# A change to a kernel

A Trainium2 kernel in raw Bass. Each change is traced through the code before it is run; then its result is given, and at the end why.

## The inputs

From the reference program:

~~~python
D_MODEL = 2048
BATCH = 1
SEQ = 512
DEPTH = 1
SB_HEADS = 8
SB_HEAD_DIM = 128
SB_WIDTH = SB_HEADS * SB_HEAD_DIM
SB_BLOCK = 128
HG_HEADS = 8
HG_KEY_DIM = 128
HG_VAL_DIM = 128
HG_K_WIDTH = HG_HEADS * HG_KEY_DIM
HG_V_WIDTH = HG_HEADS * HG_VAL_DIM
HG_CHUNK = 64
IN_COLS = 3 * SB_WIDTH + 2 * HG_K_WIDTH + 2 * HG_V_WIDTH + 2 * D_MODEL
D_FF = 5632
CONV_WIDTH = 3
EPS = 1e-6
kernel_name = "hybrid_stickbreaking_hgrn2_convffn"
_drawn_inputs = setup_inputs
def setup_inputs(seed: int = 0) -> dict:
    key = jax.random.key(seed)
    ks = jax.random.split(key, 16)
    f32 = jnp.float32
    nrm = lambda k, shape, s: jax.random.normal(k, shape, f32) * s
    return {
        "x": nrm(ks[0], (BATCH, SEQ, D_MODEL), 1.0),
        "g_mix": 1.0 + nrm(ks[1], (DEPTH, D_MODEL), 0.02),
        "w_in": nrm(ks[2], (DEPTH, D_MODEL, IN_COLS), D_MODEL ** -0.5),
        "g_q": 1.0 + nrm(ks[3], (DEPTH, SB_HEAD_DIM), 0.02),
        "g_k": 1.0 + nrm(ks[4], (DEPTH, SB_HEAD_DIM), 0.02),
        "lb_logits": nrm(ks[5], (DEPTH + 1, HG_K_WIDTH), 0.5),
        "g_hg_out": 1.0 + nrm(ks[6], (DEPTH, HG_VAL_DIM), 0.02),
        "p_a": nrm(ks[7], (DEPTH, SB_WIDTH, D_MODEL), SB_WIDTH ** -0.5),
        "p_b": nrm(ks[8], (DEPTH, HG_V_WIDTH, D_MODEL), HG_V_WIDTH ** -0.5),
        "w_o": nrm(ks[9], (DEPTH, D_MODEL, D_MODEL), D_MODEL ** -0.5),
        "g_ffn": 1.0 + nrm(ks[10], (DEPTH, D_MODEL), 0.02),
        "w_up": nrm(ks[11], (DEPTH, D_MODEL, 2 * D_FF), D_MODEL ** -0.5),
        "conv_w": nrm(ks[12], (DEPTH, CONV_WIDTH, 2 * D_FF), CONV_WIDTH ** -0.5),
        "conv_b": nrm(ks[13], (DEPTH, 2 * D_FF), 0.02),
        "w_down": nrm(ks[14], (DEPTH, D_FF, D_MODEL), D_FF ** -0.5),
    }
def setup_inputs(seed=0):
    import zlib
    import numpy as np
    out = dict(_drawn_inputs(seed))
    spreads = {}
    factors = {'g_mix': 4.102,
     'g_q': 28.393,
     'g_k': 26.674,
     'lb_logits': 2.908,
     'g_hg_out': 8.0,
     'g_ffn': 13.263,
     'conv_b': 13.085}
    for name, (base, spread) in spreads.items():
        noise = np.random.default_rng([zlib.crc32(name.encode()), seed]).standard_normal(out[name].shape)
        drawn = base * np.exp(spread * noise) if base else spread * noise
        out[name] = __import__('jax').numpy.asarray(drawn.astype(out[name].dtype))
    for name, factor in factors.items():
        out[name] = (out[name] * factor).astype(out[name].dtype)
    return out
~~~

## The kernel

This version passes the check below. Parts that the changes do not touch are left out, as marked.

~~~python
import numpy as np
import concourse.bass as bass
from concourse import mybir
F32 = mybir.dt.float32
F32R = mybir.dt.float32r
I32 = mybir.dt.int32
ALU = mybir.AluOpType
ACT = mybir.ActivationFunctionType
P = 128
SEQ = 512
DM = 2048
KT = DM // P
# ... lines 13 to 18 left out
UK = 8
UC = UK * P
WSLOTS = 4
LEAD = 2
NB = SEQ // P
# ... lines 24 to 26 left out
HEAD_UNITS = 14
HEAD_TILES = 7
HEADS_PER_BODY = 2
BODY1 = HEADS_PER_BODY * HEAD_UNITS
UNITS1 = HEADS * HEAD_UNITS
# ... lines 32 to 84 left out
DOWNS = sorted((d, c) for t in TABLE if t[0] == "down" for c, d, _, _, last in t[1] if last)
# ... lines 86 to 92 left out
TILES_G = HEADS * HEAD_TILES
# ... lines 94 to 105 left out
class Steps:
    def __init__(self, eng, sem):
        self.eng, self.sem, self.base, self.n = eng, sem, 0, 0
    def did(self, ins):
        ins.then_inc(self.sem, 1)
        self.n += 1
    def wait(self, back=0):
        self.eng.wait_ge(self.sem, self.base + (self.n - back))
def build_program(nc, x_t, wstream, wgates, wslots, wfirst, params, out_t):
# ... lines 115 to 117 left out
    T = SEQ * 4
    def sb(name, cols, at, dt=F32):
        return nc.alloc_sbuf_tensor_at(name, [P, cols], dt, offset=base + at)
    w_raw = [sb(f"w_raw{j}", UC, 8 * UC * j) for j in range(WSLOTS)]
    w_lo = [sb(f"w_lo{j}", UC, 8 * UC * j, F32R) for j in range(WSLOTS)]
    w_hi = [sb(f"w_hi{j}", UC, 8 * UC * j + 4 * UC, F32R) for j in range(WSLOTS)]
# ... lines 124 to 126 left out
    assert 4 * WC * (RAWS + 2 * PLACES) <= 8 * WSLOTS * UC
    R1 = 12 * WSLOTS * UC
# ... lines 129 to 154 left out
    S = sb("S", NB * SEQ, at)
    cq = sb("cq", 6 * P, at + NB * T)
    kc = sb("kc", SEQ, at + NB * T + 4 * 6 * P)
    pre = sb("pre", SEQ, at + NB * T + 4 * 6 * P + T)
# ... lines 159 to 161 left out
    qn, kn, v_in, v_tok = (sb(n, SEQ, tile[j]) for j, n in enumerate(("qn", "kn", "v_in", "v_tok")))
    sq, ms, rs, tmp, r_tok, og = (sb(n, SEQ, tile[4 + j]) for j, n in
                                  enumerate(("sq", "ms", "rs", "tmp", "r_tok", "og")))
# ... lines 165 to 229 left out
    bank = [nc.alloc_psum_tensor(f"bank{j}", [P, SEQ], F32) for j in range(8)]
    Z = bank[2:6]
    misc_a, misc_b = bank[6], bank[7]
    BANKS2, BANKS3 = [4, 5, 6, 7], [6, 7]
    sem = nc.alloc_semaphore
    w_in_slot = [sem(f"w_in_slot{j}") for j in range(WSLOTS)]
    g_raw_in = [sem(f"g_raw_in{j}") for j in range(RAWS)]
    w_hi_ready, w_ready = sem("w_hi_ready"), sem("w_ready")
    unit_done = sem("unit_done")
    tile_out = sem("tile_out")
# ... lines 240 to 287 left out
    act_step, dve_step = sem("act_step"), sem("dve_step")
# ... lines 289 to 323 left out
        _, at_, width = KINDS[t - 1]
# ... lines 325 to 332 left out
    def gate_unit(k):
        return WSLOTS + START_P + KP * (k + 1)
# ... lines 335 to 338 left out
    with nc.Block() as block:
        @block.sync
        def _(sp_):
            def load_unit(n, slot):
                sp_.dma_start(w_raw[slot][:, :], wstream[n, :, :]
                              if isinstance(n, int) else wstream[bass.ds(n, 1), :, :]
                              .rearrange("o p c -> (o p) c")).then_inc(w_in_slot[slot], 16)
# ... lines 346 to 355 left out
            for e, (k0, k1) in enumerate(XS):
                sp_.dma_start(x_in[:, k0 * SEQ:k1 * SEQ], x_t[:, k0 * SEQ:k1 * SEQ]).then_inc(x_arrived[e], 16)
# ... lines 358 to 363 left out
                if k1 == UK:
                    load_half(2, 0)
                if k1 == UK + 2:
# ... lines 367 to 369 left out
            with sp_.Fori(1, START_P // WSLOTS) as r:
                for slot in range(WSLOTS):
                    sp_.wait_ge(unit_done, r * WSLOTS + (slot + 1))
                    load_unit(r * WSLOTS + slot, slot)
            for lane in range(LANES):
                sp_.wait_ge(sums_step[3][lane], 16 * (NGATE // LANES))
            for j in range(PAIR_SLOTS):
                raw = j % RAWS
                if j < RAWS:
                    sp_.wait_ge(unit_done, WSLOTS + START_P - (3, 3, 2)[j])
# ... lines 380 to 385 left out
            for slot in range(WSLOTS):
                if slot == 0:
                    sp_.wait_ge(w_ready, START2 - 1)
                else:
                    sp_.wait_ge(w_ready, START2)
                    sp_.wait_ge(unit_done, START2 + slot + 1)
                load_unit(START_P + slot, slot)
            with sp_.Fori(START2 // WSLOTS + 1, START4 // WSLOTS) as r:
                for slot in range(WSLOTS):
                    sp_.wait_ge(unit_done, r * WSLOTS + (slot + 1))
                    load_unit(r * WSLOTS + (slot - PAIR_SLOTS), slot)
            for lane in range(LANES):
                sp_.wait_ge(sums_step[3][lane], 16 * ((NGATE + NPRE) // LANES))
            for n in range(NPRE):
                if n < RING:
                    sp_.wait_ge(unit_done, WSLOTS + START4 - WSLOTS + min(n, WSLOTS - 1) + 1)
# ... lines 402 to 424 left out
        def _(pool):
            n = 0
            def step(ins):
# ... lines 428 to 431 left out
            step(pool.memset(ones[:, :], 1.0))
            step(pool.memset(nones[:, :], -1.0))
            step(pool.memset(nmask[:, :], MASKED))
            step(pool.affine_select(out=ident[:, :], in_=ones[:, :], compare_op=ALU.is_equal, fill=0.0,
                                    base=0, pattern=[[-1, P]], channel_multiplier=1))
            step(pool.affine_select(out=ntri[:, :], in_=nones[:, :], compare_op=ALU.is_ge, fill=0.0,
                                    base=0, pattern=[[-1, P]], channel_multiplier=1))
            step(pool.affine_select(out=nmask[:, :], in_=nmask[:, :], compare_op=ALU.is_ge, fill=0.0,
                                    base=0, pattern=[[-1, P]], channel_multiplier=1))
            step(pool.affine_select(out=lmask[:, 0:64], in_=ones[:, 0:64], compare_op=ALU.is_equal, fill=0.0,
                                    base=0, pattern=[[-2, 64]], channel_multiplier=1))
            for s, m in enumerate(SUB):
                for t, at_, width in KINDS:
# ... lines 445 to 447 left out
                    step(pool.affine_select(out=mv, in_=ov, compare_op=ALU.is_ge, fill=0.0, base=0,
                                            pattern=[[-4 * m, g], [-m, left], [0, m]], channel_multiplier=1))
                    step(pool.affine_select(out=mv, in_=mv, compare_op=ALU.is_ge, fill=0.0, base=m - 1,
# ... lines 451 to 471 left out
            for turn in range(batches + 3):
                if turn < HEADS:
                    pool.wait_ge(unit_done, WSLOTS + turn * HEAD_UNITS + 10)
# ... lines 475 to 482 left out
            for g in range(GATES):
                if g == GATES - 2:
                    for j in range(2):
                        pool.wait_ge(gate_stored[j], 16 * 2)
                    pool.wait_ge(unit_done, gate_unit(GATE_PAIRS - 1) - 1)
                    for j in range(2):
                        load_gates(j, j)
                pool.wait_ge(tile_out, 2 + TILES_G + g + 1)
# ... lines 491 to 500 left out
            with pool.Fori(0, KT // 2 - 1) as r:
                for j in range(2):
                    pool.wait_ge(tile_out, r * 2 + (2 + TILES3 + j + 1))
                    pool.dma_start(cols(out_t, r * 2 + j), hb[j][:, :]).then_inc(h_stored[j], 16)
                    pool.dma_start(xr[j][:, :], cols(x_t, r * 2 + (j + 2))).then_inc(xr_in[j], 16)
            for j in range(2):
                c = KT - 2 + j
                pool.wait_ge(tile_out, 2 + TILES3 + c + 1)
# ... lines 509 to 526 left out
        def _(act):
            steps = Steps(act, act_step)
            def split_hi(n, slot, arrived):
                act.wait_ge(w_in_slot[slot], arrived)
                act.wait_ge(unit_done, n + 1)
                act.activation(w_hi[slot][:, :], w_raw[slot][:, :], ACT.Copy).then_inc(w_hi_ready, 1)
            def split_ahead(start, i, body, p):
                q = p + LEAD
                before = PAIR_SLOTS if start >= START_P else 0
                if isinstance(i, int):
                    n = start + i * body + q
                    if WSLOTS + 1 < n < START4:
                        split_hi(n, n % WSLOTS, 16 * ((n - before) // WSLOTS + 1))
                else:
                    assert start % WSLOTS == 0 and body % WSLOTS == 0
                    split_hi(i * body + (start + q), q % WSLOTS,
                             i * (16 * body // WSLOTS) + 16 * ((start + q - before) // WSLOTS + 1))
# ... lines 544 to 556 left out
            for k in range(KT):
                for e, (k0, _) in enumerate(XS):
                    if k == k0:
# ... lines 560 to 584 left out
            def inv_sqrt_start(ready, value, done):
                act.wait_ge(ready, value)
                steps.did(act.activation(rs[:, :], ms[:, :], ACT.Ln))
                steps.wait()
                act.activation(rs[:, :], rs[:, :], ACT.Exp, scale=-0.5).then_inc(done, 1)
            def squares_of(x):
                steps.did(act.activation(sq[:, :], x, ACT.Square))
                steps.wait()
                act.activation(sq_hi[:, :], sq[:, :], ACT.Copy).then_inc(sq_hi_ready, 1)
            def head_steps(i, hh, p):
                def per(a, b):
                    return i * (HEADS_PER_BODY * a) + (hh * a + b)
                def tile_ready(t):
                    act.wait_ge(tile_out, per(HEAD_TILES, 2 + t + 1))
                late = int(i == hh == 0)
# ... lines 600 to 611 left out
                if p == (5 if late else 1):
                    tile_ready(0)
                    squares_of(qn[:, :])
# ... lines 615 to 623 left out
                if p == 6 + 3 * late:
# ... lines 625 to 628 left out
                    steps.wait()
                    steps.did(act.activation(za[:, :], za[:, :], ACT.Exp, scale=-1.0))
                    steps.wait()
# ... lines 632 to 639 left out
                if p == 9 + 3 * late:
# ... lines 641 to 647 left out
                    act.activation(pre[:, :], pre[:, :], ACT.Sigmoid).then_inc(sig_ready, 1)
                    tile_ready(4)
                    act.activation(rs[:, :], qn[:, :], ACT.Sigmoid).then_inc(sig_ready, 1)
# ... lines 651 to 681 left out
            def phase1_body(i):
                for hh in range(HEADS_PER_BODY):
                    for p in range(HEAD_UNITS):
                        split_ahead(0, i, BODY1, hh * HEAD_UNITS + p)
                        if not i == hh == 0:
                            head_steps(i, hh - 1, HEAD_UNITS + p)
                        head_steps(i, hh, p)
            for i in range(HEADS // HEADS_PER_BODY):
                phase1_body(i)
            def gate_hi(j):
# ... lines 692 to 695 left out
                act.wait_ge(unit_done, WSLOTS + START_P + ((-1, 0, 0)[j] if j < PLACES else j - PLACES + 1))
                act.activation(g_hi[j % PLACES][:, :], g_raw[j % RAWS][:, :], ACT.Copy).then_inc(w_hi_ready, 1)
            def gate_p1(k):
                act.wait_ge(unit_done, gate_unit(k))
                if k > 0:
                    act.wait_ge(tile_out, 2 + TILES_G + GATE_TILES + 2 * k)
                act.activation(gg_sum[:, 0:HALF], bank[gate_bank(k)][:, 0:HALF], ACT.Copy).then_inc(gp1_ready, 1)
# ... lines 703 to 706 left out
            def y_high(c):
                if c == 0:
                    steps.wait()
                if c == 2:
                    act.wait_ge(yb_ready, HEADS)
                act.wait_ge(unit_done, gate_unit(GATE_PAIRS - 2) + c + 1)
                act.activation(y_hi[:, c * YC:(c + 1) * YC], y_raw[:, c * YC:(c + 1) * YC],
                               ACT.Copy).then_inc(y_hi_ready, 1)
            for u in range(2 * GATE_TILES):
# ... lines 716 to 721 left out
                head_steps(HEADS // HEADS_PER_BODY, -1, HEAD_UNITS + u)
# ... lines 723 to 752 left out
            def tile3(c):
                i = c // 2
                act.wait_ge(tile_out, 2 + TILES3 + c + 1)
# ... lines 756 to 783 left out
            act.wait_ge(unit_done, WSLOTS + START4 - 2)
# ... lines 785 to 790 left out
            def p1_copy(n, f):
# ... lines 792 to 798 left out
                act.activation(g_sum[:, 0:HALF], bank[b0][:, 0:HALF], ACT.Copy).then_inc(p1_ready, 1)
# ... lines 800 to 815 left out
            def take_down(n, d, slots_done):
# ... lines 817 to 821 left out
                act.activation(stage_of(d)[0][:, :], bank[GROUP + d % GROUP][:, :], ACT.Copy).then_inc(down_out, 1)
            act.sem_inc(down_out, GROUP)
            def position(n):
# ... lines 825 to 832 left out
                if at_ == 2:
                    act.wait_ge(unit_done, WSLOTS + START4)
# ... lines 835 to 876 left out
                if f == FT - 1:
# ... lines 878 to 886 left out
                    if q > CYCLE:
                        for c, d, _, _, last in TABLE[n - 1][1]:
                            if last and d < len(DOWNS) - LAST:
# ... lines 890 to 893 left out
        def _(dve):
            steps = Steps(dve, dve_step)
            def split_lo(n, slot):
                dve.wait_ge(w_hi_ready, n + 1)
                dve.tensor_tensor(w_lo[slot][:, :], w_raw[slot][:, :], w_hi[slot][:, :].bitcast(F32),
                                  ALU.subtract).then_inc(w_ready, 1)
            def split_ahead(start, i, body, p):
                q = p + LEAD
                if isinstance(i, int):
                    n = start + i * body + q
                    if WSLOTS + 1 < n < START4:
                        split_lo(n, n % WSLOTS)
                else:
                    split_lo(i * body + (start + q), q % WSLOTS)
            dve.sem_inc(tile_out, 2)
# ... lines 909 to 936 left out
            steps.wait()
# ... lines 938 to 952 left out
            steps.wait()
            steps.did(dve.tensor_tensor(x_sq[:, 0:XC], x_sq[:, 0:XC], x_sq[:, 2 * XC:3 * XC], ALU.add))
            steps.wait()
            steps.did(dve.tensor_tensor(x_sq[:, 0:XC // 2], x_sq[:, 0:XC // 2], x_sq[:, XC // 2:XC], ALU.add))
            steps.wait()
# ... lines 958 to 960 left out
            steps.wait()
            steps.did(dve.reciprocal(lb[:, 3 * HEADS:4 * HEADS], lb[:, 2 * HEADS:3 * HEADS]))
            steps.wait()
            steps.did(dve.tensor_tensor(lb[:, 0:HEADS], lb[:, 0:HEADS], lb[:, 3 * HEADS:4 * HEADS], ALU.mult))
            steps.wait()
# ... lines 966 to 969 left out
            def newton(st, out):
                st.did(dve.tensor_tensor(tmp[:, :], rs[:, :], rs[:, :], ALU.mult))
                st.wait()
                st.did(dve.tensor_tensor(tmp[:, :], tmp[:, :], ms[:, :], ALU.mult))
                st.wait()
                st.did(dve.tensor_scalar(tmp[:, :], tmp[:, :], -0.5, 1.5, ALU.mult, ALU.add))
                st.wait()
                st.did(dve.tensor_tensor(out, tmp[:, :], rs[:, :], ALU.mult))
                st.wait()
# ... lines 979 to 985 left out
            def neighbours():
                X = halves(xl[:, 2 * STAGE4:2 * STAGE4 + SEQ], 1)
                F_, G_, Q, K = (halves(t, 1) for t in (pre, suf, qn, kn))
                steps.did(dve.tensor_copy(G_[:, :, 0, :], F_[:, :, 1, :]))
                steps.did(dve.tensor_tensor(X[:, :, 1, :], Q[:, :, 1, :], F_[:, :, 1, :], ALU.mult))
                steps.wait()
# ... lines 992 to 994 left out
                steps.wait()
# ... lines 996 to 999 left out
            def stage4(s):
# ... lines 1001 to 1006 left out
                F_, Q = (t[:, :].rearrange("p (b g f) -> p b g f", b=NB, g=g) for t in (pre, qn))
# ... lines 1008 to 1012 left out
                steps.wait()
                steps.did(dve.tensor_tensor(two[:, :, :, 1, :], one[:, :, :, 2, :], full(2), ALU.mult))
                steps.did(dve.tensor_tensor(two[:, :, :, 0, :], one[:, :, :, 1, :], full(1), ALU.mult))
                steps.wait(1)
                steps.did(dve.tensor_tensor(three_[:, :, :, 0, :], two[:, :, :, 1, :], full(1), ALU.mult))
                decay(suf, m, 0, pre, 1)
                steps.wait()
                decay(pre, m, 1, pre, 0)
                steps.wait()
                decay(suf, 2 * m, 0, pre, 1)
                steps.wait()
                decay(pre, 2 * m, 1, pre, 0)
                steps.wait()
            def select(rnd):
                def put(dst, mask_, data, last):
                    ins = dve.copy_predicated(dst, mask_, data)
                    if last:
                        ins.then_inc(sel_ready, 1)
                    else:
                        steps.did(ins)
                        steps.wait()
                        dve.memset(wait_cell[:, :], 0.0)
                for s in ROUND[rnd]:
                    g = P // (4 * SUB[s])
                    for half in range(2):
                        for t, o, w in KINDS:
                            bk = stage_bank(s, 2 * half)[:, 0:2 * VC4].rearrange("p (b c) -> p b c", b=2)
                            put(sub_columns(s, t, half),
                                stage_mask(s, t).rearrange("p (g f) -> p g f", g=g).bitcast(I32)
                                .unsqueeze(1).broadcast_to((P, 2, g, w // g)),
                                bk[:, :, o:o + w].rearrange("p b (g f) -> p b g f", g=g),
                                rnd == 1 and half == 1 and t == KINDS[-1][0])
                if rnd == 0:
                    put(diagonal(1), lmask[:, 0:64].rearrange("p (j r) -> p j r", r=1).bitcast(I32)
                        .unsqueeze(1).broadcast_to((P, NB, 64, 1)),
                        misc_b[:, 0:256].rearrange("p (b j r) -> p b j r", b=NB, r=1), True)
# ... lines 1049 to 1055 stand in the diff
                    dve.wait_ge(unit_done, per(HEAD_UNITS, WSLOTS + (4 if late and t < 2 else 2 * t + 2)))
                    b = t if late and t < 4 else (hh * HEAD_TILES + t) % 2
                    dve.tensor_tensor(out, bank[b][:, :], r_tok[:, :], ALU.mult).then_inc(tile_out, 1)
                def normed(k, x, gain):
                    dve.wait_ge(rs_ready, nth(k))
                    newton(steps, tmp[:, :])
                    return dve.scalar_tensor_tensor(out=x, in0=x, scalar=gain, in1=tmp[:, :],
                                                    op0=ALU.mult, op1=ALU.mult)
                def values_lo(k):
                    dve.wait_ge(vt_ready, per(2, k))
                    dve.tensor_tensor(v_lo2[:, :], v_tok[:, 0:2 * P], v_hi2[:, :].bitcast(F32),
                                      ALU.subtract).then_inc(v_lo_ready, 1)
                def rows_lo(high, k):
                    dve.wait_ge(high, per(1, 1))
                    for b in range(2):
                        ins = dve.tensor_tensor(S_lo[:, ROW[b]:ROW[b + 1]], S[:, b * SEQ + b * P:(b + 1) * SEQ],
                                                S_hi[:, ROW[b]:ROW[b + 1]].bitcast(F32), ALU.subtract)
                    ins.then_inc(S_lo_ready, 1)
                def squares_lo(k):
                    dve.wait_ge(sq_hi_ready, nth(k))
                    dve.tensor_tensor(sq_lo[:, :], sq[:, :], sq_hi[:, :].bitcast(F32),
                                      ALU.subtract).then_inc(sq_ready, 1)
                late = int(i == hh == 0)
                def nth(which):
                    if which == "out":
                        return per(3, 3 if i == HEADS // HEADS_PER_BODY else 5)
                    return per(3, int(which == "k")) + late
                if late and p == 4:
                    token_mean(1, misc_b)
# ... lines 1085 to 1091 stand in the diff
                    if late:
                        take(2, v_in[:, :])
                if p == 3 and not late:
                    take(1, kn[:, :])
                    squares_lo("k")
                    normed("q", qn[:, :], gq_s[:, :]).then_inc(qk_ready, 1)
                if p in SUMSQ[late]:
                    k = SUMSQ[late][p]
                    if k == "k" and late:
                        squares_lo("k")
                        normed("q", qn[:, :], gq_s[:, :]).then_inc(qk_ready, 1)
                    dve.wait_ge(ssq_done, nth(k))
                    mean_square(misc_a, P, ms_ready)
                if late and p == 8:
                    take(3, pre[:, :])
                if p == (8 if late else 5):
                    normed("k", kn[:, :], col(par, P_GK)).then_inc(qk_ready, 1)
                    if not late:
                        take(2, v_in[:, :])
                if p == 6 + 3 * late:
                    dve.wait_ge(z_done, per(1, 1))
                    for b in range(NB):
                        ins = dve.tensor_tensor(Z[b][:, b * P:(b + 1) * P], Z[b][:, b * P:(b + 1) * P],
                                                mask[:, :], ALU.add)
                    ins.then_inc(z_masked, 1)
                if p == 7 + 3 * late:
                    if not late:
                        take(3, pre[:, :])
                    dve.wait_ge(log1p_ready, per(1, 1))
                    for b in range(NB):
                        ins = dve.scalar_tensor_tensor(out=sp[:, ROW[b]:ROW[b + 1]], in0=Z[b][:, b * P:SEQ],
# ... lines 1123 to 1138 left out
                if p == 9 + late:
                    values_lo(1)
                    take(4, qn[:, :])
                    dve.memset(suf[:, :], 1.0)
                if p == 10 + 2 * late:
                    rows_lo(prob_ready, 1)
                    dve.wait_ge(sig_ready, per(3, 1))
                    steps.did(dve.tensor_scalar(pre[:, :], pre[:, :], col(lb, per(1, HEADS)),
                                                col(lb, per(1, 0)), ALU.mult, ALU.add))
                    dve.wait_ge(sig_ready, per(3, 2))
                    dve.tensor_tensor(qn[:, :], qn[:, :], rs[:, :], ALU.mult).then_inc(silu_done, 1)
                    steps.wait()
                    steps.did(dve.tensor_scalar(kn[:, :], pre[:, :], -1.0, 1.0, ALU.mult, ALU.add))
                    steps.wait()
                    dve.wait_ge(silu_done, per(2, 1))
                if p == 11 + late:
                    take(5, v_in[:, :])
                    dve.tensor_tensor(prod[:, 0:SEQ], qn[:, :], kn[:, :], ALU.mult).then_inc(prod_ready, 1)
                    neighbours()
                    stage4(0)
                if p == 12 + late:
                    dve.wait_ge(prod_hi_ready, per(1, 1))
                    dve.tensor_tensor(prod_lo[:, :], prod[:, :], prod_hi[:, :].bitcast(F32),
                                      ALU.subtract).then_inc(prod_lo_ready, 1)
                    stage4(1)
                    dve.sem_inc(xl_ready, 1)
                if p == 13 + late:
                    values_lo(2)
                    take(6, og[:, :])
                    stage4(2)
# ... lines 1169 to 1177 stand in the diff
                                                pre[:, 3 * P - 1:3 * P], None, ALU.mult))
                    steps.did(dve.tensor_scalar(cq[:, P:2 * P], cq[:, 3 * P:4 * P],
                                                pre[:, 2 * P - 1:2 * P], None, ALU.mult))
                    steps.wait()
                    dve.tensor_scalar(cq[:, 2 * P:3 * P], cq[:, 4 * P:5 * P],
                                      pre[:, 2 * P - 1:2 * P], None, ALU.mult).then_inc(xl_ready, 1)
                if p == 15:
                    dve.wait_ge(mix_done, per(2, 1))
                    dve.wait_ge(lev_done, per(2, 1))
                    dve.memset(wait_cell[:, :], 0.0)
                    select_diagonal()
                if p == 15 + late:
                    dve.wait_ge(diagonal_taken, per(1, 1))
                    dve.memset(wait_cell[:, :], 0.0)
                    select(0)
                if p == 17 + late:
                    dve.wait_ge(lev_done, per(2, 2))
                    dve.memset(wait_cell[:, :], 0.0)
                    select(1)
                if p == 18 + late:
                    rows_lo(S_hi_ready, 2)
                if p == 20:
                    squares_lo("out")
                if p == 23:
                    yb = cols(y_raw, per(1, HEADS))
                    steps.did(normed("out", yb, col(par, P_GH)))
# ... lines 1204 to 1216 stand in the diff
                j = t % 2
                if t > 1:
                    dve.wait_ge(gate_stored[j], 16 * (t // 2))
                dve.wait_ge(unit_done, WSLOTS + START_G + 2 * t + 2)
                dve.tensor_tensor(g_out[j][:, :], bank[t % 2][:, :], r_tok[:, :], ALU.mult).then_inc(tile_out, 1)
            def u_whole(kp):
                if kp == 0:
                    dve.wait_ge(mix_done, 2 * HEADS)
                if kp == 2:
                    dve.wait_ge(ssq_done, 3 * HEADS)
                at_ = 2 * kp * SEQ
                dve.tensor_tensor(u_raw[kp][:, :], u_hi[:, at_:at_ + 2 * SEQ].bitcast(F32),
                                  u_lo[:, at_:at_ + 2 * SEQ].bitcast(F32), ALU.add).then_inc(u_raw_ready, 1)
            def u_sums(kp):
                u = u_raw[kp]
                dve.wait_ge(u_raw_ready, kp + 1)
                dve.wait_ge(t_kp_ready, kp)
                dve.tensor_tensor(part(t_raw, 0), part(u, 1), part(u, 0), ALU.subtract).then_inc(gt_step, 1)
                dve.tensor_tensor(part(t_raw, 1), part(u, 3), part(u, 1), ALU.subtract)
                dve.wait_ge(gt_step, 2 * kp + 1)
                dve.tensor_tensor(part(t_raw, 2), part(u, 3), part(t_raw, 0), ALU.subtract).then_inc(gt_step, 1)
                dve.wait_ge(gt_step, 2 * kp + 2)
                dve.tensor_tensor(part(t_raw, 3), part(u, 2), part(t_raw, 2), ALU.subtract).then_inc(gt_ready, 1)
            def low_sums(kp):
                dve.wait_ge(t_hi_ready, kp + 1)
                dve.tensor_tensor(t_lo[kp][:, :], t_raw[:, :], t_hi[kp][:, :].bitcast(F32),
                                  ALU.subtract).then_inc(t_kp_ready, 1)
            def gate_sums(j):
                w, u = g_raw[j % RAWS], j // 2
                dve.wait_ge(g_raw_in[j % RAWS], 16 * (j // RAWS + 1))
# ... lines 1247 to 1258 left out
            def gate_pair(k, q):
                b0, done = gate_bank(k), 5 * k
                stores = 16 * ((GATE_TILES + 2 * k) // 2)
                if q == 0:
                    dve.wait_ge(gp1_ready, k + 1)
                    dve.tensor_tensor(gu_sum[:, :], bank[b0][:, HALF:SEQ], gg_sum[:, 0:HALF],
                                      ALU.subtract).then_inc(gate_step, 1)
                    dve.wait_ge(gate_step, done + 1)
                    dve.tensor_tensor(gv_sum[:, :], gu_sum[:, :], bank[b0 + 3][:, 0:HALF],
                                      ALU.subtract).then_inc(gate_step, 1)
                    dve.scalar_tensor_tensor(out=gg_sum[:, HALF:SEQ], in0=bank[b0 + 2][:, HALF:SEQ], scalar=-1.0,
                                             in1=gu_sum[:, :], op0=ALU.mult, op1=ALU.subtract).then_inc(gate_step, 1)
                if q == 1:
                    dve.wait_ge(gate_stored[1], stores)
                    dve.wait_ge(gate_step, done + 2)
                    dve.tensor_tensor(g_out[1][:, :].rearrange("p (a c) -> p a c", a=2),
                                      gv_sum[:, :].unsqueeze(1).broadcast_to((P, 2, HALF)),
                                      bank[b0 + 2][:, :].rearrange("p (a c) -> p a c", a=2), ALU.add).then_inc(gate_step, 1)
                if q == 2:
                    dve.wait_ge(gate_stored[0], stores)
                    dve.wait_ge(gate_step, done + 3)
                    dve.tensor_tensor(g_out[0][:, :], bank[b0 + 1][:, :], gg_sum[:, :], ALU.add).then_inc(gate_step, 1)
                if q > 2:
                    dve.wait_ge(gate_step, done + (5, 4)[q - 3])
                    dve.tensor_tensor(g_out[q - 3][:, :], g_out[q - 3][:, :], r_tok[:, :],
                                      ALU.mult).then_inc(tile_out, 1)
# ... lines 1285 to 1289 left out
            for u in range(2 * GATE_TILES):
# ... lines 1291 to 1304 left out
                head_steps(HEADS // HEADS_PER_BODY, -1, HEAD_UNITS + u)
                if u > 0 and u % 2 == 0:
                    gate_tile(u // 2 - 1)
            for j in range(PAIR_SLOTS):
# ... lines 1309 to 1312 left out
                else:
                    split_lo(START_P + j + 2, (j + 2) % WSLOTS)
# ... lines 1315 to 1331 left out
            def two_branches(i):
                for c in range(2):
                    for p in range(2):
# ... lines 1335 to 1341 left out
                        dve.wait_ge(unit_done, i * 4 + (WSLOTS + START2 + 2 * c + p + 1))
                        dve.tensor_tensor((tmp, og)[p][:, :], bank[BANKS2[2 * c + p]][:, :], g,
                                          ALU.mult).then_inc(tile_out, 1)
                        if p == 1:
                            mr = cols(m_raw, i * 2 + c)
                            dve.wait_ge(tile_out, i * 4 + (2 + TILES2 + 2 * c + 2))
# ... lines 1348 to 1356 left out
            steps.wait()
            acc0 = steps.n
            def tile3(c):
# ... lines 1360 to 1364 left out
                dve.wait_ge(unit_done, WSLOTS + done)
                dve.tensor_tensor(hb[j][:, :], bank[BANKS3[j]][:, :], xr[j][:, :], ALU.add).then_inc(tile_out, 1)
                dve.wait_ge(h_sq_ready, c + 1)
                steps.wait()
# ... lines 1369 to 1428 left out
            def combine(n, f):
# ... lines 1430 to 1432 left out
                dve.tensor_tensor(u_sum[:, :], bank[b0][:, HALF:SEQ], g_sum[:, 0:HALF],
                                  ALU.subtract).then_inc(dve4_step, 1)
                dve.wait_ge(dve4_step, fn * DVE_STEPS4 + 1)
                dve.tensor_tensor(v_sum[:, :], u_sum[:, :], bank[b0 + 3][:, 0:HALF],
                                  ALU.subtract).then_inc(dve4_step, 1)
                dve.scalar_tensor_tensor(out=g_sum[:, HALF:SEQ], in0=bank[b0 + 2][:, HALF:SEQ], scalar=-1.0,
                                         in1=u_sum[:, :], op0=ALU.mult, op1=ALU.subtract).then_inc(dve4_step, 1)
            def take_up(n, f):
# ... lines 1441 to 1443 left out
                dve.tensor_tensor(a_pad[1][:, PAD:PAD + SEQ].rearrange("p (a c) -> p a c", a=2),
                                  v_sum[:, :].unsqueeze(1).broadcast_to((P, 2, HALF)),
                                  bank[b0 + 2][:, :].rearrange("p (a c) -> p a c", a=2), ALU.add).then_inc(dve4_step, 1)
                dve.wait_ge(dve4_step, fn * DVE_STEPS4 + 3)
                dve.tensor_tensor(a_pad[0][:, PAD:PAD + SEQ], bank[b0 + 1][:, :], g_sum[:, :],
# ... lines 1449 to 1460 left out
            def conv_tap(n, f, which, tap):
# ... lines 1462 to 1468 left out
                ins = dve.scalar_tensor_tensor(out=y[:, :], in0=a_pad[which][:, PAD - 2 + tap:PAD - 2 + tap + SEQ],
# ... lines 1470 to 1487 left out
            def position(n):
# ... lines 1489 to 1493 left out
                if at_ == 0:
                    tile3(KT - 1)
                    steps.wait()
# ... lines 1497 to 1504 left out
                if at_ == 6:
                    token_mean(2, bank[7])
# ... lines 1507 to 1555 left out
                        normalise(n, f)
                        conv_tap(n, f, 0, 1)
                        conv_tap(n, f, 0, 0)
                    if q == KP + 1:
                        conv_tap(n, f, 1, 1)
                        conv_tap(n, f, 1, 0)
                        product(n, f)
                    if q == KP + 3:
                        s_low(n, f)
            for n in range(SLOTS):
                position(n)
            dve.wait_ge(part_sum_in, 16)
            dve.wait_ge(slot_done, SLOTS - 1)
            dve.tensor_tensor(last_out[:, 0:SEQ], bank[GROUP + DOWNS[-2][0] % GROUP][:, :], part_sum[:, 0:SEQ],
                              ALU.add).then_inc(last_ready, 1)
            for half in range(2):
                at_ = HALF * half
                if half == 0:
                    dve.wait_ge(half_done, 1)
                else:
                    dve.wait_ge(slot_done, SLOTS)
                dve.tensor_tensor(last_out[:, SEQ + at_:SEQ + at_ + HALF],
                                  bank[half][:, 0:HALF],
                                  part_sum[:, SEQ + at_:SEQ + at_ + HALF], ALU.add).then_inc(last_ready, 1)
        @block.tensor
        def _(pe):
            pe.sem_inc(unit_done, WSLOTS)
            def three(out, slot, kk, hi, lo, first, last):
                wh = w_hi[slot][:, kk * P:(kk + 1) * P]
                wl = w_lo[slot][:, kk * P:(kk + 1) * P]
# ... lines 1586 to 1595 stand in the diff
                    ins = three(bank[b][:, :], slot, kk, cols(hi, k0 + kk), cols(lo, k0 + kk),
                                first and kk == 0, last and kk == UK - 1)
                ins.then_inc(unit_done, 1)
            def first_products(n, kk0, kk1):
                b, k0, first, last = n % 2, UK * (n // 2), n < 2, n >= 2
                for kk in range(kk0, kk1):
                    half, k = kk // (UK // 2), k0 + kk
                    wh, wl = w_hi[n][:, kk * P:(kk + 1) * P], w_lo[n][:, kk * P:(kk + 1) * P]
                    pe.wait_ge((half_hi, w_hi_ready)[half], n + 1)
                    pe.wait_ge(u_hi_ready, k + 1)
                    nc.tensor.matmul(bank[b][:, :], wh, cols(u_hi, k), start=first and kk == 0, stop=False)
                    pe.wait_ge((half_ready, w_ready)[half], n + 1)
                    nc.tensor.matmul(bank[b][:, :], wl, cols(u_hi, k), start=False, stop=False)
                    pe.wait_ge(u_ready, k + 1)
                    ins = nc.tensor.matmul(bank[b][:, :], wh, cols(u_lo, k), start=False,
                                           stop=last and kk == UK - 1)
                if kk1 == UK:
                    ins.then_inc(unit_done, 1)
            def warm_up():
                pe.wait_ge(const_step, 1)
                for _ in range(WARM):
                    nc.tensor.matmul(misc_a[:, 0:P], ones[:, :], ones[:, :], start=True, stop=True)
            def sum_squares(out, x):
                return nc.tensor.matmul(out[:, :], ones[:, :], x, start=True, stop=True)
            def sum_split_squares():
                nc.tensor.matmul(misc_a[:, :], ones_r[:, :], sq_hi[:, :], start=True, stop=False)
                return nc.tensor.matmul(misc_a[:, :], ones_r[:, :], sq_lo[:, :], start=False, stop=True)
            def to_tokens():
                for b in range(NB):
                    ins = nc.tensor.transpose(misc_b[:, b * P:(b + 1) * P], v_in[:, b * P:(b + 1) * P], ident[:, :])
# ... lines 1626 to 1653 left out
            def head_steps(i, hh, p):
                def per(a, b):
                    return i * (HEADS_PER_BODY * a) + (hh * a + b)
                late = int(i == hh == 0)
# ... lines 1658 to 1661 left out
                if p in SUMSQ[late] and not (late and p < HEAD_UNITS):
# ... lines 1663 to 1666 left out
                if p == 6 + 3 * late:
# ... lines 1668 to 1670 left out
                    for b in range(NB):
                        ins = nc.tensor.matmul(Z[b][:, b * P:SEQ], kn[:, b * P:(b + 1) * P], qn[:, b * P:SEQ],
                                               start=True, stop=True, skip_group_check=True)
                    ins.then_inc(z_done, 1)
                if p == 7 + late:
                    pe.wait_ge(tile_out, per(HEAD_TILES, 2 + 2 + 1))
# ... lines 1677 to 1695 left out
                if p == 12 + late:
                    pe.wait_ge(tile_out, per(HEAD_TILES, 2 + 5 + 1))
                    to_tokens()
                if p == 14 + late:
# ... lines 1700 to 1702 left out
                    for part in (prod_hi, prod_lo):
                        nc.tensor.matmul(misc_a[:, :], ones_r[:, :], part[:, 0:SEQ],
                                         start=part is prod_hi, stop=part is prod_lo)
                    for part in (prod_hi, prod_lo):
                        nc.tensor.matmul(misc_b[:, 0:NP - SEQ], ones_r[:, :], part[:, SEQ:NP],
                                         start=part is prod_hi, stop=part is prod_lo)
                    levels(0).then_inc(lev_done, 1)
                if p == 16 + late:
                    pe.wait_ge(xl_ready, per(2, 2))
                    pe.wait_ge(sel_ready, per(2, 1))
                    nc.tensor.matmul(Z[2][:, 0:3 * P], kc[:, 0:P], cq[:, 0:3 * P], start=True, stop=True)
                    nc.tensor.matmul(Z[3][:, 0:2 * P], kc[:, P:2 * P], cq[:, 3 * P:5 * P], start=True, stop=True)
                    nc.tensor.matmul(Z[3][:, 2 * P:3 * P], kc[:, 2 * P:3 * P], cq[:, 5 * P:6 * P],
                                     start=True, stop=True)
                    levels(1).then_inc(lev_done, 1)
                if p == 19 + late:
                    pe.wait_ge(S_lo_ready, per(2, 2))
                    pe.wait_ge(v_lo_ready, per(2, 2))
                    pe.wait_ge(cross_ready, per(1, 1))
                    mix(misc_b)
            def first_squares(which):
                pe.wait_ge(sq_ready, which + 1)
                sum_split_squares().then_inc(ssq_done, 1)
            MIDDLE = {5: sum_x, 7: lambda: first_squares(0), 8: lambda: first_squares(1)}
            def phase1_body(i):
                for hh in range(HEADS_PER_BODY):
                    late = i == hh == 0
                    for p in range(HEAD_UNITS):
                        t, half = divmod(p, 2)
                        if half == 0 and not (late and t in (2, 3)):
                            pe.wait_ge(tile_out, i * (HEADS_PER_BODY * HEAD_TILES) + (hh * HEAD_TILES + t + 1))
                        if late and p == 0:
                            for kk0, kk1 in ((0, 2), (2, 4), (4, UK)):
                                for n in range(2):
                                    first_products(n, kk0, kk1)
                        elif late and p == 2:
                            first_products(2, 0, UK)
                        elif late and p == 3:
                            unit(3, 3, 1, u_hi, u_lo, UK, False, True)
                        elif not (late and p == 1):
# ... lines 1743 to 1749 stand in the diff
            warm_up()
            for i in range(HEADS // HEADS_PER_BODY):
                phase1_body(i)
            for u in range(2 * GATE_TILES):
                t, half = divmod(u, 2)
                if half == 0:
                    pe.wait_ge(tile_out, TILES_G + t + 1)
                unit(START_G + u, u % WSLOTS, t % 2, u_hi, u_lo, UK * half, half == 0, half == 1)
                head_steps(HEADS // HEADS_PER_BODY, -1, HEAD_UNITS + u)
            def gate_slot(j):
                k, kp = divmod(j, KP)
                n = START_P + j
                b0 = gate_bank(k)
                if kp == 0:
                    if k == 0:
                        pe.wait_ge(ms_ready, 3 * HEADS)
                    else:
                        pe.wait_ge(tile_out, 2 + TILES_G + GATE_TILES + 2 * (k - 1))
                if k == 0:
                    pe.wait_ge(t_kp_ready, kp + 1)
                pe.wait_ge(w_ready, n + 1)
                even, odd = 2 * kp * SEQ, (2 * kp + 1) * SEQ
                for w, x, b, half in PRODUCTS:
                    out = bank[b0 + b][:, half * HALF:(half + 1) * HALF]
                    wh, wl = (blocks(t[j % PLACES], w) for t in (g_hi, g_lo))
                    if x >= T1:
                        xh, xl_ = part(t_hi[kp], x - T1), part(t_lo[kp], x - T1)
                    else:
                        at_ = {B21: odd, B22: odd + HALF, B11: even}[x]
                        xh, xl_ = u_hi[:, at_:at_ + HALF], u_lo[:, at_:at_ + HALF]
# ... lines 1780 to 1782 left out
                ins.then_inc(unit_done, 1)
            for j in range(PAIR_SLOTS):
                gate_slot(j)
            pe.wait_ge(tile_out, 2 + TILES2 - 2)
            for p in range(4):
                unit(START2 + p, p, BANKS2[p], y_hi, y_lo, UK * (p % 2), True, True, y_ready, GROUP)
            with pe.Fori(1, KT // 2) as i:
                for p in range(4):
                    pe.wait_ge(tile_out, i * 4 + (TILES2 + p - 1))
                    unit(i * 4 + (START2 + p), p, BANKS2[p], y_hi, y_lo, UK * (p % 2), True, True)
            def unit3(i, p, c, half):
                if half == 0:
                    pe.wait_ge(tile_out, i * 2 + (TILES3 + c + 1))
                pe.wait_ge(m_ready, UK * (half + 1))
                unit(i * 4 + (START3 + p), p, BANKS3[c], m_hi, m_lo, UK * half, half == 0, half == 1)
# ... lines 1798 to 1802 left out
            def up_slot(n):
# ... lines 1804 to 1812 left out
                for w, x, b, half in PRODUCTS:
                    out = bank[4 * (f == 1) + b][:, half * HALF:(half + 1) * HALF]
# ... lines 1815 to 1820 left out
            def in_halves(ring, at_, fs, first):
                for half in range(2):
                    here = slice(HALF * half, HALF * (half + 1))
                    out = bank[half][:, 0:HALF]
                    for kk, f in enumerate(fs, at_):
                        wh, wl = (t[ring][:, kk * P:(kk + 1) * P] for t in (w4_hi, w4_lo))
                        sh, sl = s_hi[f % 8][:, here], s_lo[f % 8][:, here]
                        nc.tensor.matmul(out, wh, sh, start=first and f == fs[0], stop=False)
                        nc.tensor.matmul(out, wh, sl, start=False, stop=False)
                        ins = nc.tensor.matmul(out, wl, sh, start=False, stop=not first and f == fs[-1])
                    if half == 0 and not first:
                        ins.then_inc(half_done, 1)
                return ins
            def down_slot(n):
                at_, ring, loads = place(n)
                kk = 0
                pe.wait_ge(first_out, 1)
                pe.wait_ge(w4_ready, at_ + 1)
                for c, d, fs, first, last in entry(n)[1]:
                    pe.wait_ge(s_ready, fs[-1] + 1)
                    pe.wait_ge(down_out, d + 1)
                    if d == DOWNS[-1][0]:
                        ins = in_halves(ring, kk, fs, first)
                        continue
                    out = bank[GROUP + d % GROUP][:, :]
                    for f in fs:
                        wh, wl = (t[ring][:, kk * P:(kk + 1) * P] for t in (w4_hi, w4_lo))
                        sh, sl = s_hi[f % 8][:, :], s_lo[f % 8][:, :]
                        nc.tensor.matmul(out, wh, sh, start=first and f == fs[0], stop=False)
                        nc.tensor.matmul(out, wh, sl, start=False, stop=False)
                        ins = nc.tensor.matmul(out, wl, sh, start=False, stop=last and f == fs[-1])
                        kk += 1
                ins.then_inc(slot_done, 1)
            def slot4(n):
# ... lines 1855 to 1858 left out
                if n == 3:
                    pe.wait_ge(tile_out, 2 + TILES3 + KT)
                    pe.wait_ge(sumsq_ready, 2)
                    sum_squares(bank[7], tmp[:, :]).then_inc(rms_sum, 1)
            for n in range(SLOTS):
                slot4(n)
def column_tiles(w):
    k, n = w.shape
    return w.reshape(k // UC, UK, P, n // P, P).transpose(3, 0, 2, 1, 4).reshape(n // P, k // UC, P, UC)
def gate_tiles():
    return [7 * HEADS + which * KT + c for c in range(KT) for which in range(2)]
def weight_stream(w_in, p_a, p_b, w_o):
# ... lines 1871 to 1873 left out
    for h in range(H):
        order = [h, H + h, 2 * H + h, 4 * H + h, 3 * H + h, 5 * H + h, 6 * H + h]
        for t, c in enumerate(order):
            s[h * HEAD_UNITS + 2 * t:h * HEAD_UNITS + 2 * t + 2] = wi[c]
# ... lines 1878 to 1891 left out
def slot_stream(w_up, w_down):
# ... lines 1893 to 1897 left out
    for n, slot in enumerate(TABLE):
        if slot[0] == "up":
            s[n] = up[slot[1], slot[2]]
        else:
            s[n] = np.concatenate([down[:, f, part[0]] for part in slot[1] for f in part[2]], axis=1)
# ... lines 1903 to 1934 left out
~~~

## The check

Each version is built for the chip and then run in the instruction-level simulator with its race detector on. The run must end, and the outputs must be finite and agree with the reference within bounds. A version can fail by a data race, a semaphore race, a deadlock, NaN or inf, wrong values, a read of memory that it has not written, or a refusal by the build. The simulator fills memory that was never written with NaN and refuses most reads of bytes that still belong to an earlier tile.

## Change 1, to the kernel above

~~~diff
--- before.py
+++ after.py
@@ -1049,7 +1049,11 @@
             def select_diagonal():
                 dve.copy_predicated(diagonal(0), ident[:, :].bitcast(I32).unsqueeze(1).broadcast_to((P, NB, P)),
                                     misc_a[:, :].rearrange("p (b t) -> p b t", b=NB)).then_inc(diagonal_taken, 1)
-            def head_steps(i, hh, p):
+            def cross_queries():
+                steps.did(dve.tensor_tensor(cq[:, 3 * P:4 * P], qn[:, 2 * P:3 * P], pre[:, 2 * P:3 * P], ALU.mult))
+                steps.did(dve.tensor_tensor(cq[:, 5 * P:6 * P], qn[:, 3 * P:4 * P], pre[:, 3 * P:4 * P], ALU.mult))
+                steps.did(dve.tensor_tensor(cq[:, 0:P], qn[:, P:2 * P], pre[:, P:2 * P], ALU.mult))
+            def head_steps(i, hh, p, taken=False):
                 def per(a, b):
                     return i * (HEADS_PER_BODY * a) + (hh * a + b)
                 def take(t, out):
@@ -1085,7 +1089,8 @@
                 if late and p == 5:
                     token_factor(1, r_tok[:, :])
                 if p == (5 if late else 1):
-                    take(0, qn[:, :])
+                    if not taken:
+                        take(0, qn[:, :])
                     if late:
                         take(1, kn[:, :])
                     squares_lo("q")
@@ -1169,9 +1174,8 @@
                 if p == 14 + late:
                     dve.wait_ge(sig_ready, per(3, 3))
                     dve.tensor_tensor(og[:, :], og[:, :], rs[:, :], ALU.mult).then_inc(silu_done, 1)
-                    steps.did(dve.tensor_tensor(cq[:, 3 * P:4 * P], qn[:, 2 * P:3 * P], pre[:, 2 * P:3 * P], ALU.mult))
-                    steps.did(dve.tensor_tensor(cq[:, 5 * P:6 * P], qn[:, 3 * P:4 * P], pre[:, 3 * P:4 * P], ALU.mult))
-                    steps.did(dve.tensor_tensor(cq[:, 0:P], qn[:, P:2 * P], pre[:, P:2 * P], ALU.mult))
+                    if not late:
+                        cross_queries()
                     steps.did(dve.tensor_tensor(kc[:, 0:3 * P], kn[:, 0:3 * P], suf[:, 0:3 * P], ALU.mult))
                     steps.wait(2)
                     steps.did(dve.tensor_scalar(cq[:, 4 * P:5 * P], cq[:, 5 * P:6 * P],
@@ -1204,13 +1208,22 @@
                     steps.wait()
                     dve.wait_ge(silu_done, per(2, 2))
                     dve.tensor_tensor(yb, yb, og[:, :], ALU.mult).then_inc(yb_ready, 1)
+            def take_first(i, hh):
+                t = hh * HEAD_TILES
+                steps.wait()
+                dve.wait_ge(unit_done, i * BODY1 + hh * HEAD_UNITS + WSLOTS + 2)
+                dve.tensor_tensor(qn[:, :], bank[t % 2][:, :], r_tok[:, :], ALU.mult).then_inc(tile_out, 1)
             def phase1_body(i):
                 for hh in range(HEADS_PER_BODY):
                     for p in range(HEAD_UNITS):
+                        second = i == 0 and hh == p == 1
+                        if second:
+                            cross_queries()
+                            take_first(i, hh)
                         split_ahead(0, i, BODY1, hh * HEAD_UNITS + p)
                         if not i == hh == 0:
                             head_steps(i, hh - 1, HEAD_UNITS + p)
-                        head_steps(i, hh, p)
+                        head_steps(i, hh, p, taken=second)
             for i in range(HEADS // HEADS_PER_BODY):
                 phase1_body(i)
             def gate_tile(t):
@@ -1586,10 +1599,10 @@
                 nc.tensor.matmul(out, wh, hi, start=first, stop=False)
                 nc.tensor.matmul(out, wh, lo, start=False, stop=False)
                 return nc.tensor.matmul(out, wl, hi, start=False, stop=last)
-            def unit(n, slot, b, hi, lo, k0, first, last, ready=None, step=None, middle=None):
+            def unit(n, slot, b, hi, lo, k0, first, last, ready=None, step=None, middle=None, at_=UK // 2):
                 pe.wait_ge(w_ready, n + 1)
                 for kk in range(UK):
-                    if middle is not None and kk == UK // 2:
+                    if middle is not None and kk == at_:
                         middle()
                     if ready is not None and kk % step == 0:
                         pe.wait_ge(ready, (k0 + kk) // step + 1)
@@ -1743,7 +1756,7 @@
                             unit(i * BODY1 + (hh * HEAD_UNITS + p), (hh * HEAD_UNITS + p) % WSLOTS,
                                  t if late and t < 4 else (hh * HEAD_TILES + t) % 2,
                                  u_hi, u_lo, UK * half, half == 0, half == 1,
-                                 middle=MIDDLE.get(p) if late else None)
+                                 middle=MIDDLE.get(p) if late else None, at_=6 if p == 5 else UK // 2)
                         if not late:
                             head_steps(i, hh - 1, HEAD_UNITS + p)
                         head_steps(i, hh, p)
~~~

### Trace

1. The hunks in diff order.
 - `cross_queries()` is new: three products `qn*pre` into `cq` (columns 3P:4P, 5P:6P, 0:P), each counted by `steps.did`. `head_steps` gains `taken`.
 - `take(0, qn)` is skipped when `taken` is true.
 - At `p == 14 + late`, the three products run inline only when `not late`.
 - `take_first(i, hh)` is new: `steps.wait()`, a wait on `unit_done`, then `bank[t % 2] * r_tok` into `qn`, with an increment of `tile_out`.
 - `phase1_body` calls both for `i == 0 and hh == p == 1`, before `split_ahead`, and passes `taken=second`.
 - PE `unit` gains `at_`, and the loop passes 6 when `p == 5`.

2. Which call loses its products, and which call supplies them? Here `late = int(i == hh == 0)`, so the guarded step fires for head 0 at p = 15. That call is `head_steps(0, 0, HEAD_UNITS + 1)`, made at i=0, hh=1, p=1, which is exactly where `second` holds. Every other head has late = 0 and takes the inline path at p = 14. For i>0 the previous head appears as hh=-1, again with late = 0. Each head therefore gets its three products once.

3. Does the replacement take match the skipped one? The old `take(0)` at i=0, hh=1 waits for `per(14, 4 + 2)` = 14+6 = 20 and uses bank (7+0)%2 = 1. `take_first` has t = 7, bank 1, and waits for 0*28 + 14 + 4 + 2 = 20. Unit 15 brings `unit_done` to 4+16 = 20, so both halves of the tile are complete. `tile_out` stood at 2+7 = 9 after head 0's tile 6 and becomes 10. No other take lies between, so the count's meaning is unchanged. The next writer of bank 1 is unit 18 (t=2), which waits for 7+2+1 = 10. PE cannot overwrite the bank early.

4. Can the earlier wait form a cycle? Unit 15 needs `w_ready` at 16. DVE issues `split_lo(15)` when hh*14+p+2 = 15, at hh=0, p=13, which is before this point; `split_lo(16)` follows at hh=1, p=0. Unit 14 needs `tile_out` 8, which `take(5)` gives at head 0's p=12 (2+6). PE reaches unit 15 after `head_steps(0,0,14)` and `head_steps(0,1,0)`, and DVE has already issued its own p=14 work: `values_lo(2)`, `take(6)`, `stage4(2)`. The level products at PE p=15 come after unit 15 in PE order. ACT's `split_hi(15)` needs `unit_done` 16, supplied by unit 11. The printed waits contain no cycle.

5. Are `qn` and `pre` final when `cross_queries` reads them? Head 0's SiLU product writes `qn` with `silu_done`, and p=12 waits for that semaphore. The last write of `pre` is in `stage4(2)` at p=14, which ends `decay(pre, 2 * m, 1, pre, 0)` then `steps.wait()`. The call is the next DVE work after that step and the non-late p=0 step. Both operands are settled.

6. Does the write of `qn` overtake a reader on DVE? The Trainium skill's VectorE page says that the pipeline drain is no data-visibility fence, so it is not relied on here: a wait or an explicit drain is looked for. `take_first` opens with `steps.wait()`, which covers the three products and all counted reads in `neighbours` and `stage4`. The uncounted reader is `prod[:, 0:SEQ] = qn * kn` with `prod_ready`. DVE waits at p=13 for `prod_hi_ready`, which follows that product. Closed on DVE.

7. Does another engine still read head 0's `qn`? ACT's sigmoid of `qn` is covered by `sig_ready` at `per(3, 2)`, waited for at p=12. ACT's squares fed `sq_hi_ready`, long consumed. PE's score product reads `qn` before `z_done`, waited for at p=9. What remains is `levels(0)`, issued by PE after unit 15. Formerly `take(0)` followed `dve.wait_ge(lev_done, per(2, 1))` in `select_diagonal`'s step, and now it precedes it. The body of `levels` is left out. The printed producers send query factors into `xl` (`X` in `neighbours`), and no printed level product names `qn`.

8. Does the earlier `tile_out` 10 release another engine too soon? ACT's p=1 step does `tile_ready(0)`, 2+7+1 = 10, then `squares_of(qn)`, which writes `sq` and `sq_hi`. Their head 0 readers finished before the mean squares that DVE consumed. If `sq_hi` shared bytes with `prod_hi`, PE's p=15 reads would no longer be protected by `lev_done`; the placement lines are left out, so that cannot be decided. `sq_lo` is still written by `squares_lo("q")`, after the `lev_done` wait.

9. Is `cq` free earlier? The products no longer sit behind `sig_ready` at `per(3, 3)`. Head 0 is the first user of `cq`, so no earlier level product reads it. Should its bytes once have held softplus rows, `rows_lo(prob_ready, 1)` at p=12 already waited for the probabilities derived from them. `cq` lies after `S`, outside it.

10. Do the remaining `cq` steps still see their inputs? At p=15 with late = 1, only `kc` is counted before `steps.wait(2)`. The target is n-2, and `take_first` has already waited for the three products, so columns 3P:4P and 5P:6P are complete. The two scalings read `cq` and `pre`, not `qn`. The next `steps.wait()` covers both, then the final product increments `xl_ready`. No remaining p=15 or p=16 DVE line reads head 0's `qn`; `select(0)` and `select_diagonal` use masks and PSUM.

11. Step 8 leaves the consumers of the new `qn` in order: ACT squares it after `tile_out` 10; `normed("q", ...)` rewrites it at p=3, after `ssq_done` and `rs_ready`. `r_tok` was made by `token_factor` at p=5 and used by five takes since. Same dtypes and shapes as the old instruction.

12. The PE hunk: `MIDDLE[5]` is `sum_x`, moved from kk=4 to kk=6 inside unit 5. UK is 8, so kk=6 occurs and the sum is issued once. Unit 5 needs `w_ready` 6, from `split_lo(5)` at DVE p=3, before the `token_mean` at p=4 that needs the sum. Units 7 and 8 keep kk=4, and non-late heads pass `None`. The sum lands in `misc_b`, not the unit's bank, so the accumulation group in that bank is not disturbed.

13. The riskiest new access is the early write of `qn`. `steps.wait()`, `prod_hi_ready`, `sig_ready` and `z_done` close its printed readers. The residual doubt is hidden aliasing or a hidden read in `levels`, which would show as a data race. The printed lines hold no fault, so the forecast is a pass.

Verdict before the run: it passes the check (chance of passing: 80 in 100).

### Result

The version passed the check.

## Why change 1 passed

A near version failed with a data race:

~~~text
RaceCondition: Single-core race (core 0)
READ(qn_96) without proper synchronization with prior op WRITE(qn_96) which is DVE instruction #134, but this READ is only synchronized with DVE instructions through #132.
Prior Instruction I-6280 : DVE TensorTensor wait:S[unit_done]>=20 out=[dt.float32@qn_96_set:[[512, 128], [1, 512]]] in=[dt.float32@bank1_set:[[512, 128], [1, 512]], dt.float32@r_tok_104_set:[[512, 128], [1, 512]]] op=AluOpType.mult  update:S[tile_out]++1
[cut]
~~~

From that version to this one:

~~~diff
--- before.py
+++ after.py
@@ -1050,4 +1050,8 @@
                 dve.copy_predicated(diagonal(0), ident[:, :].bitcast(I32).unsqueeze(1).broadcast_to((P, NB, P)),
                                     misc_a[:, :].rearrange("p (b t) -> p b t", b=NB)).then_inc(diagonal_taken, 1)
+            def cross_queries():
+                steps.did(dve.tensor_tensor(cq[:, 3 * P:4 * P], qn[:, 2 * P:3 * P], pre[:, 2 * P:3 * P], ALU.mult))
+                steps.did(dve.tensor_tensor(cq[:, 5 * P:6 * P], qn[:, 3 * P:4 * P], pre[:, 3 * P:4 * P], ALU.mult))
+                steps.did(dve.tensor_tensor(cq[:, 0:P], qn[:, P:2 * P], pre[:, P:2 * P], ALU.mult))
             def head_steps(i, hh, p, taken=False):
                 def per(a, b):
@@ -1171,7 +1175,6 @@
                     dve.wait_ge(sig_ready, per(3, 3))
                     dve.tensor_tensor(og[:, :], og[:, :], rs[:, :], ALU.mult).then_inc(silu_done, 1)
-                    steps.did(dve.tensor_tensor(cq[:, 3 * P:4 * P], qn[:, 2 * P:3 * P], pre[:, 2 * P:3 * P], ALU.mult))
-                    steps.did(dve.tensor_tensor(cq[:, 5 * P:6 * P], qn[:, 3 * P:4 * P], pre[:, 3 * P:4 * P], ALU.mult))
-                    steps.did(dve.tensor_tensor(cq[:, 0:P], qn[:, P:2 * P], pre[:, P:2 * P], ALU.mult))
+                    if not late:
+                        cross_queries()
                     steps.did(dve.tensor_tensor(kc[:, 0:3 * P], kn[:, 0:3 * P], suf[:, 0:3 * P], ALU.mult))
                     steps.wait(2)
@@ -1208,4 +1211,5 @@
             def take_first(i, hh):
                 t = hh * HEAD_TILES
+                steps.wait()
                 dve.wait_ge(unit_done, i * BODY1 + hh * HEAD_UNITS + WSLOTS + 2)
                 dve.tensor_tensor(qn[:, :], bank[t % 2][:, :], r_tok[:, :], ALU.mult).then_inc(tile_out, 1)
@@ -1213,8 +1217,9 @@
                 for hh in range(HEADS_PER_BODY):
                     for p in range(HEAD_UNITS):
-                        split_ahead(0, i, BODY1, hh * HEAD_UNITS + p)
                         second = i == 0 and hh == p == 1
                         if second:
+                            cross_queries()
                             take_first(i, hh)
+                        split_ahead(0, i, BODY1, hh * HEAD_UNITS + p)
                         if not i == hh == 0:
                             head_steps(i, hh - 1, HEAD_UNITS + p)
~~~

The change pulls head 1's tile 0 into `qn` ahead of `head_steps(0, 0, 15)`, which in the passing kernel still read head 0's `qn` for three `cq` products. There the order, with the `steps.wait()` calls between, protected them: the products stood at `p == 14 + late`, and `take(0, qn[:, :])` came only in the later call for p=1.

In the near version `take_first` already ran early, but the products stayed inline. The message names the early write: `wait:S[unit_done]>=20`, out `qn_96`, in `bank1` and `r_tok_104`, DVE #134. A later read of `qn_96` is synchronized only through #132. The reader is cut; likely it is the first `cq` product. Even if ordered, it would have read head 1's query (not run).

Here `cross_queries()` runs before `take_first`, and `if not late:` removes the inline copy for that head. Its inputs are settled: `silu_done` was awaited at p=12 and `stage4(2)` ends in `steps.wait()`. `take_first` opens with `steps.wait()`, so the three reads complete before the overwrite. The message's rule is that a read must be synchronized with the earlier write, and the Trainium skill's VectorE page says likewise that the drain on that engine does not make a same-engine read-after-write safe. Counts match too: unit 15 gives `unit_done` 20, and `tile_out` goes from 9 to 10.

On a chip. No chip run of this version is shown, and a pass in the simulator leaves that open.

The trace in hindsight. The forecast was right. Steps 2, 5, 6 and 10 decided it: products once per head, settled inputs, `steps.wait()` before the write, no later DVE read of head 0's `qn`.

Step 11 is false: "used by five takes since"; head 0 takes tiles 0 to 6, seven takes. Step 12 is false: "from split_lo(5) at DVE p=3"; there n = 3 + 2 = 5 and `WSLOTS + 1 < n` is 5 < 5, so nothing is split, and unit 5's split stands in left-out lines.

Step 6's counted `stage4` reads, step 7's `levels` and step 8's placement rested on left-out lines. The pass shows that the race detector found no such conflict in the simulator.

To carry over. When a write into a reused buffer is hoisted ahead of another step on the same engine, list every read of the old contents in the steps it now passes; each needs to move before the write, with a wait or an explicit drain between.
